# A change to a kernel

A Trainium2 kernel in Tile. Each change is traced through the code before it is run; then its result is given, and at the end why.

## The inputs

From the reference program:

~~~python
D_MODEL = 2048
BATCH = 1
SEQ = 256
DEPTH = 1
CHUNK = 64
D_MIX = D_MODEL
FOX_HEAD_DIM = 128
FOX_WIDTH = D_MIX // 2
FOX_HEADS = FOX_WIDTH // FOX_HEAD_DIM
Q_BLOCK = 128
MLSTM_HEAD_DIM = 256
MLSTM_WIDTH = D_MIX - FOX_WIDTH
MLSTM_HEADS = MLSTM_WIDTH // MLSTM_HEAD_DIM
CONV_K = 4
PEER_HEADS = 8
N_KEYS = 128
N_EXPERTS = N_KEYS * N_KEYS
PEER_TOPK = 16
PEER_QDIM = 256
PEER_TOKEN_BLOCK = 128
RMS_EPS = 1e-6
N_MOD = 6
kernel_name = "hybrid_fox_mlstm_peer_block"
_drawn_inputs = setup_inputs
def setup_inputs(seed: int = 0) -> dict:
    key = jax.random.key(seed)
    ks = jax.random.split(key, 24)
    n = jax.random.normal
    L = DEPTH
    in_cols = 3 * FOX_WIDTH + FOX_HEADS + 4 * MLSTM_WIDTH + 2 * MLSTM_HEADS
    return {
        "x": n(ks[0], (BATCH, SEQ, D_MODEL), jnp.float32),
        "c": n(ks[1], (BATCH, D_MODEL), jnp.float32),
        "w_ada": n(ks[2], (L, D_MODEL, N_MOD * D_MODEL), jnp.float32) * (0.5 * D_MODEL ** -0.5),
        "b_ada": n(ks[3], (L, N_MOD * D_MODEL), jnp.float32) * 0.02,
        "norm1_gain": 1.0 + 0.02 * n(ks[4], (L, D_MODEL), jnp.float32),
        "norm2_gain": 1.0 + 0.02 * n(ks[5], (L, D_MODEL), jnp.float32),
        "w_in": n(ks[6], (L, D_MODEL, in_cols), jnp.float32) * D_MODEL ** -0.5,
        "fox_f_bias": 3.0 + 0.1 * n(ks[7], (L, FOX_HEADS), jnp.float32),
        "fox_q_gain": 1.0 + 0.02 * n(ks[8], (L, FOX_HEAD_DIM), jnp.float32),
        "fox_k_gain": 1.0 + 0.02 * n(ks[9], (L, FOX_HEAD_DIM), jnp.float32),
        "mlstm_conv_w": n(ks[10], (L, CONV_K, 2 * MLSTM_WIDTH), jnp.float32) * CONV_K ** -0.5,
        "mlstm_conv_b": 0.02 * n(ks[11], (L, 2 * MLSTM_WIDTH), jnp.float32),
        "mlstm_i_bias": -1.0 + 0.1 * n(ks[12], (L, MLSTM_HEADS), jnp.float32),
        "mlstm_f_bias": 3.0 + 0.1 * n(ks[13], (L, MLSTM_HEADS), jnp.float32),
        "mlstm_head_gain": 1.0 + 0.02 * n(ks[14], (L, MLSTM_WIDTH), jnp.float32),
        "w_out": n(ks[15], (L, D_MIX, D_MODEL), jnp.float32) * D_MIX ** -0.5,
        "peer_w_query": n(ks[16], (L, D_MODEL, PEER_HEADS * PEER_QDIM), jnp.float32) * D_MODEL ** -0.5,
        "peer_sub_keys_1": n(ks[17], (L, N_KEYS, PEER_QDIM // 2), jnp.float32) * (PEER_QDIM // 2) ** -0.5,
        "peer_sub_keys_2": n(ks[18], (L, N_KEYS, PEER_QDIM // 2), jnp.float32) * (PEER_QDIM // 2) ** -0.5,
        "peer_expert_down": n(ks[19], (L, N_EXPERTS, D_MODEL), jnp.float32) * D_MODEL ** -0.5,
        "peer_expert_up": n(ks[20], (L, N_EXPERTS, D_MODEL), jnp.float32) * PEER_HEADS ** -0.5,
    }
def setup_inputs(seed=0):
    import zlib
    import numpy as np
    out = dict(_drawn_inputs(seed))
    spreads = {}
    factors = {'b_ada': 3.353,
     'norm1_gain': 8.0,
     'norm2_gain': 6.42,
     'fox_f_bias': 8.0,
     'fox_q_gain': 8.0,
     'fox_k_gain': 8.0,
     'mlstm_conv_b': 200.0,
     'mlstm_i_bias': 200.0,
     'mlstm_f_bias': 64.0,
     'mlstm_head_gain': 200.0,
     'mlstm_conv_w': 8.0}
    for name, (base, spread) in spreads.items():
        noise = np.random.default_rng([zlib.crc32(name.encode()), seed]).standard_normal(out[name].shape)
        drawn = base * np.exp(spread * noise) if base else spread * noise
        out[name] = __import__('jax').numpy.asarray(drawn.astype(out[name].dtype))
    for name, factor in factors.items():
        out[name] = (out[name] * factor).astype(out[name].dtype)
    return out
~~~

## The kernel

This version passes the check below. Parts that the changes do not touch are left out, as marked.

~~~python
from contextlib import ExitStack
import concourse.bass as bass
import concourse.tile as tile
from concourse import mybir
from concourse._compat import with_exitstack
F32 = mybir.dt.float32
F32R = mybir.dt.float32r
BF16 = mybir.dt.bfloat16
I32 = mybir.dt.int32
U32 = mybir.dt.uint32
AF = mybir.ActivationFunctionType
ALU = mybir.AluOpType
AX = mybir.AxisListType
PSUM = bass.MemoryType.PSUM
DRAM = bass.MemoryType.DRAM
P = 128
D = 2048
KD = D // P
T = 256
NT = T // P
EPS = 1e-6
NEG = -3.0e38
# ... lines 23 to 25 left out
FOX_H = 8
ML_H = 4
PEER_H = 8
TOPK = 16
R_F, R_B, R_I = 0, 32, 64
NNORM = 2 * FOX_H
GROUPS = (2, 4, 4, 4, 2)
LOOK = 7
MSTEP = (4, 5, 7, 9)
FSTEP = (12, 13, 15, 16, 17, 18, 19, 20)
GATES_AT = (3, 5, 7)
RATES = (0.5, 1.5, 1.2, 1.5, 0.8)
SPARE = 6
KU = 12
FY = D - KU * P
P_WEIGHTS, P_MIXERS, P_NORM = 300, 300, 200
class InOrder:
    def __init__(self, tc, engine):
        self.tc, self.engine = tc, engine
    def __getattr__(self, name):
        f = getattr(self.engine, name)
        def call(*args, **kwargs):
            return self.tc.keep_in_program_order(f(*args, **kwargs))
        return call
class AllInOrder:
    def __init__(self, tc, nc):
        for name in ("vector", "scalar", "tensor", "gpsimd", "sync"):
            setattr(self, name, InOrder(tc, getattr(nc, name)))
@with_exitstack
def hybrid_block(ctx: ExitStack, tc: tile.TileContext, x, c, wada, cst, shp, wst, wg, wmv, wfv,
                 wmo, wout, wq, down, up, upr, out):
    nc = tc.nc
    const = ctx.enter_context(tc.tile_pool(name="const", bufs=1))
    ring = ctx.enter_context(tc.tile_pool(name="ring", bufs=4))
    small = ctx.enter_context(tc.tile_pool(name="small", bufs=2))
    psum = ctx.enter_context(tc.tile_pool(name="psum", bufs=4, space=PSUM))
    dram = ctx.enter_context(tc.tile_pool(name="dram", bufs=1, space=DRAM))
    def bank(shape, tag="ps"):
        return psum.tile(shape, F32, tag=tag, name=tag)
    loads = [0]
    def load(src, shape, tag=None):
        loads[0] += 1
        t = ring.tile(shape, F32, tag=tag or ("raw", "rawb")[loads[0] % 2], name="raw", bufs=2)
        nc.sync.dma_start(t, src)
        return t
    def split(src, hi, lo):
        nc.scalar.activation(hi, src, AF.Copy)
        nc.vector.tensor_tensor(lo, src, hi.bitcast(F32), op=ALU.subtract)
    def weights(src, shape, pri=P_WEIGHTS, raw=None):
        if raw is None:
            raw = load(src, shape)
        hi = ring.tile(shape, F32R, tag="hi", name="whi", bufs=2)
        lo = ring.tile(shape, F32R, tag="lo", name="wlo", bufs=2)
        with tc.high_priority(offset=pri):
            nc.scalar.activation(hi, raw, AF.Copy)
            nc.vector.tensor_tensor(lo, raw, hi.bitcast(F32), op=ALU.subtract)
        return hi, lo
    pending = []
    credit = [0.0]
    rate = [0.0]
    spare = [False]
    def some_ada():
        credit[0] += rate[0]
        while pending and credit[0] >= 1:
            credit[0] -= 1
            ada(*pending.pop(0))
    ones = const.tile([P, P], F32, name="ones")
    nc.vector.memset(ones, 1.0)
    mod = const.tile([P, 6 * KD], F32, name="mod")
    xt = const.tile([P, KD, T], F32, name="xt")
    hs = const.tile([P, 2, KD, T], F32R, tag="hs", name="hs")
    hh, hl = hs[:, 0], hs[:, 1]
    pa = tc.tile_pool(name="pa", bufs=1)
    pool_a = pa.__enter__()
    cb = const.tile([P, D], F32, name="cb")
    sq = [ring.tile([P, 8, T], F32, tag=tag, name="sq", bufs=2) for tag in ("hi", "lo")]
# ... lines 102 to 105 left out
    cs = const.tile([P, C_END], F32, name="cs")
    nc.sync.dma_start(cs, cst)
    sh = const.tile([P, 2 * P], F32, name="sh")
# ... lines 109 to 111 left out
    identb = const.tile([P, P], BF16, name="identb")
    nc.vector.tensor_copy(identb, ident)
    maskb = const.tile([P, P], BF16, name="maskb")
    eps = const.tile([P, 1], F32, name="eps")
    nc.vector.memset(eps, EPS)
    one = const.tile([P, 1], F32, name="one")
    nc.vector.memset(one, 1.0)
    wide = const.tile([P, 2 * NNORM], F32, name="wide")
    nc.vector.memset(wide, 0.0)
    nc.vector.memset(wide[:, NNORM:NNORM + 1], 1.0)
    nid = const.tile([P, FOX_H], F32R, name="nid")
    nc.vector.tensor_scalar(nid, ident[:, 0:FOX_H], -1.0, None, op0=ALU.mult)
    identw = const.tile([P, P], F32R, name="identw")
    nc.vector.tensor_copy(identw, ident)
    identr = identw[:NNORM, 0:NNORM]
    sel = const.tile([P, ML_H], F32R, name="sel")
    nc.vector.tensor_tensor(sel, ident[:, R_I:R_I + ML_H], ident[:, R_B:R_B + ML_H], op=ALU.subtract)
    qgain = const.tile([P, 1], F32, name="qgain")
    nc.vector.tensor_scalar(qgain, cs[:, C_FQ:C_FQ + 1], float(P) ** -0.5, None, op0=ALU.mult)
    mask = pool_a.tile([P, P], F32, tag="w", name="mask", bufs=2)
# ... lines 132 to 137 left out
    def early(m, k):
        t = pool_a.tile([P, D], F32, tag="x8", name="early", bufs=8)
        nc.sync.dma_start(t, wada[m, k])
        return t
    def ada(m, k, raw=None):
        last = SCALE1 < m < GATE2 and k == KD - 1
        if raw is None:
            raw = early(m, k) if spare[0] else load(wada[m, k], [P, D])
        col = m * KD + k
        nc.vector.scalar_tensor_tensor(raw, raw, 1.0, cb, op0=ALU.mult, op1=ALU.mult,
                                       accum_out=mod[:, col:col + 1])
        if last:
# ... lines 150 to 155 left out
    def x8(name, dt=F32):
        return pool_a.tile([P, 8, T], dt, tag="x8", name=name, bufs=8)
    def rinv(ms):
        rt = small.tile([P, NT], F32, tag="rt", name="rt")
        nc.scalar.activation(rt, ms, AF.Sqrt, bias=eps, scale=1.0 / D)
        nc.vector.reciprocal(rt, rt)
        row = bank([P, T], "at")
        for t in range(NT):
            nc.tensor.matmul(row[:, t * P:(t + 1) * P], rt[:, t:t + 1].to_broadcast([P, P]), ident,
                             start=True, stop=True)
        return row
    plan = [("a", k, 0) for k in range(GROUPS[0])]
    ahead, end = GROUPS[0], 0
    for i, size in enumerate(GROUPS):
        end += size
        more = GROUPS[i + 1] if i + 1 < len(GROUPS) else 0
        for n in range(4):
            for j in range(size // 2):
                plan.append(("w", n, (end - size) // 2 + j))
                step = n * (size // 2) + j + 1
                while ahead < end + more and (ahead - end + 1) * 2 * size <= step * more + 2:
                    plan.append(("a", ahead, 0))
                    ahead += 1
    issued = {}
    issue = [0]
    def fetch(j):
        kind, a, b = plan[j]
        if kind == "a":
            issued[j] = (early(SHIFT1, a), early(SCALE1, a))
        else:
            issued[j] = load(wst[a, b], [P, 2, 1024])
    def run_ahead(i, look):
        cost = 0
        for j in range(i, len(plan)):
            cost += 2 if plan[j][0] == "a" else 1
            if cost > look:
                break
            if j >= issue[0]:
                fetch(j)
                issue[0] = j + 1
    def ahead_done(i):
        return all(kind == "w" for kind, *_ in plan[i:])
    def norm(sums):
        for n in (2, 1):
            nc.vector.tensor_tensor(sums[:, 0:n], sums[:, 0:n], sums[:, n:2 * n], op=ALU.add)
        ms = bank([P, T], "at")
        nc.tensor.matmul(ms, ones, sums[:, 0], start=True, stop=True)
        r = pool_a.tile([P, T], F32, tag="h", name="r", bufs=2)
        nc.scalar.activation(r, ms, AF.Sqrt, bias=eps, scale=1.0 / D)
        nc.vector.reciprocal(r, r)
        return r
# ... lines 207 to 217 left out
    def first_mod(k, tiles):
# ... lines 219 to 222 left out
        sc = small.tile([P, 2], F32, tag="sc", name="sc", bufs=4)
# ... lines 224 to 232 left out
    part = [None]
    def columns(n, kp, raw):
        k0 = max(sum(GROUPS[:i]) for i in range(len(GROUPS)) if sum(GROUPS[:i]) <= 2 * kp)
        k1 = min(sum(GROUPS[:i + 1]) for i in range(len(GROUPS)) if sum(GROUPS[:i + 1]) > 2 * kp)
        if 2 * kp == k0:
            part[0] = [bank([P, 2, T], "at" if n % 2 else "ps") for _ in range(4)]
        o = part[0]
        native = n == 3
        if not native:
            wh, wl = weights(None, [P, 2, 1024], 0, raw)
        for kk in range(2):
            k = 2 * kp + kk
            for b in range(8):
                ob = o[b // 2][:, b % 2]
                cols = slice(b * P, (b + 1) * P)
                flags = dict(start=(k == k0 and b % 2 == 0), skip_group_check=True)
                ends = k == k1 - 1 and b % 2 == 1
                if native:
                    nc.tensor.matmul(ob, raw[:, kk, cols], xt[:, k], stop=ends, **flags)
                    continue
                nc.tensor.matmul(ob, wh[:, kk, cols], hh[:, k], stop=False, **flags)
# ... lines 254 to 256 left out
        if 2 * kp + 2 == k1:
            if k0 == 0:
                dst[n] = x8("qk")
            for i in range(4):
                d = dst[n][:, 2 * i:2 * i + 2]
                if k0 == 0:
                    nc.scalar.activation(d, o[i], AF.Copy)
                else:
                    nc.vector.tensor_tensor(d, d, o[i], op=ALU.add)
    pending += [(m, k) for m in (GATE1, SHIFT2, SCALE2) for k in range(KD)]
    for i, (kind, a, b) in enumerate(plan):
        run_ahead(i, LOOK)
        if kind == "w" and ahead_done(i):
            rate[0] = RATES[0]
            spare[0] = True
            some_ada()
        if kind == "a":
            first_mod(a, issued.pop(i))
        else:
            columns(a, b, issued.pop(i))
    mq, mk, fq, fk = dst
    def gemm_p(src, rh, rl, w=None):
        wh, wl = w or weights(src, [P, KD, P])
        some_ada()
        o = bank([P, T])
        for k in range(KD):
            nc.tensor.matmul(o, wh[:, k], rh(k), start=(k == 0), stop=False)
            nc.tensor.matmul(o, wh[:, k], rl(k), start=False, stop=False)
            nc.tensor.matmul(o, wl[:, k], rh(k), start=False, stop=(k == KD - 1))
        return o
    def h_hi(k):
        return hh[:, k]
    def h_lo(k):
        return hl[:, k]
# ... lines 291 to 323 left out
    zs = [pool_a.tile([P, T], F32R, name=f"z{i}") for i in range(2)]
    split(z, *zs)
    def conv(b):
        x1 = (mq if b < 8 else mk)[:, b % 8]
        acc = pool_a.tile([P, T], F32, tag="h", name="cacc", bufs=2)
        w = [cs[:, C_CW + 4 * b + j:C_CW + 4 * b + j + 1] for j in range(4)]
        nc.scalar.activation(acc, x1, AF.Identity, bias=cs[:, C_CB + b:C_CB + b + 1], scale=w[3])
        for j in (2, 1, 0):
            d = 3 - j
            nc.vector.scalar_tensor_tensor(acc[:, d:], x1[:, :T - d], w[j], acc[:, d:], op0=ALU.mult,
                                           op1=ALU.add)
        nc.scalar.activation(x1, acc, AF.Silu)
    def normalisers(squares, count, size):
# ... lines 337 to 346 left out
        rs = [pool_a.tile([NNORM, T], F32R, tag=f"r{i}", name=f"r{i}", bufs=2) for i in range(2)]
        split(rn, *rs)
        yield rs
    def squared(src):
        sq = pool_a.tile([P, T], F32, tag="fsq", name="fsq", bufs=2)
        nc.scalar.activation(sq, src, AF.Square)
        return sq
    def norm_row(rn, j):
        o = bank([P, T], "at")
        for i in range(2):
            nc.tensor.matmul(o, identr[:, j:j + 1].to_broadcast([NNORM, P]), rn[i], start=(i == 0), stop=(i == 1))
        return o
    def transposed(w):
        tp = bank([P, 3, P], "at")
        nc.tensor.transpose(tp[:, 0], w[:, 0, 0:P], ident)
        nc.tensor.transpose(tp[:, 1], w[:, 1, 0:P], ident)
        nc.tensor.transpose(tp[:, 2], w[:, 1, P:T], ident)
        wt = pool_a.tile([P, 3, P], F32, bufs=3, tag="wt", name="wt")
        nc.scalar.activation(wt, tp, AF.Copy)
        return wt
    def weighted(o, v, wt):
        nc.tensor.matmul(o, v[0], wt[:, 0:2], start=True, stop=False, skip_group_check=True)
        nc.tensor.matmul(o[:, P:T], v[1], wt[:, 2], start=False, stop=True, skip_group_check=True)
    def mlstm(h):
        w = pool_a.tile([P, NT, T], F32, bufs=2, tag="w", name="w")
        for t in range(NT):
# ... lines 373 to 379 left out
            mm = small.tile([P, 4], F32, tag="mm", name="mm", bufs=4)
# ... lines 381 to 403 left out
    def mlstm_norm():
        rn = next(mnorm)
        for h in range(ML_H):
            rb = norm_row(rn, h)
            for j in range(2):
                b = 2 * h + j
                nc.vector.scalar_tensor_tensor(mq[:, b], rb, cs[:, C_HG + b:C_HG + b + 1], mq[:, b],
                                               op0=ALU.mult, op1=ALU.mult)
    mv = pool_a.tile([P, NT, 1024], F32, tag="x8", name="mv", bufs=8)
    fv = pool_a.tile([P, NT, 1024], F32, tag="x8", name="fv", bufs=8)
    cath = [None, None]
    catl = [None, None]
    def fox(h):
        w = pool_a.tile([P, NT, T], F32, bufs=2, tag="w", name="w")
        for t in range(NT):
# ... lines 419 to 427 left out
            mm = small.tile([P, 4], F32, tag="mm", name="mm", bufs=4)
# ... lines 429 to 440 left out
    def fox_norm(h):
        if h == 0:
            rn_fox.append(next(fnorm))
        for d, j, gain in ((fq, h, qgain), (fk, FOX_H + h, cs[:, C_FK:C_FK + 1])):
            rb = norm_row(rn_fox[0], j)
            nc.vector.scalar_tensor_tensor(d[:, h], rb, gain, d[:, h], op0=ALU.mult, op1=ALU.mult)
    rn_fox = []
    def gemm_o():
        cath[1], catl[1] = x8("mh", F32R), x8("ml", F32R)
        gate = []
        for b in range(8):
            o = gemm_p(wmo[b], h_hi, h_lo)
            nc.scalar.activation(xt[:, 8 + b], o, AF.Copy)
            gate.append(b)
            if b in GATES_AT:
                for b in gate:
                    e = xt[:, 6 + b % 2]
                    nc.scalar.activation(e, xt[:, 8 + b], AF.Sigmoid)
                    nc.vector.tensor_tensor(mq[:, b], mq[:, b], e, op=ALU.mult)
                    split(mq[:, b], cath[1][:, b], catl[1][:, b])
                gate = []
            yield
    def steps():
        for ch in range(2):
            yield from gemm_t(wmv, mv, ch)
        for ch in range(2):
            yield from gemm_t(wfv, fv, ch)
        yield from gemm_o()
    def mlstm_head(h):
        mlstm(h)
        next(mnorm)
        next(mnorm)
    todo = {i: [] for i in range(24)}
    for h in range(ML_H):
        todo[h] += [(conv, b) for b in (2 * h, 2 * h + 1, 8 + 2 * h, 9 + 2 * h)] + [(next, fnorm)] * 4
        todo[MSTEP[h]].append((mlstm_head, h))
    todo[MSTEP[3] + 1].append((mlstm_norm,))
    for h in range(FOX_H):
        todo[FSTEP[h] - 5].append((fox_norm, h))
        todo[FSTEP[h]].append((fox, h))
    cath[0], catl[0] = x8("fh", F32R), x8("fl", F32R)
    for i, _ in enumerate(steps()):
        rate[0] = RATES[1 + i // 8]
        spare[0] = i < SPARE
        with tc.high_priority(offset=P_MIXERS):
            for f, *a in todo[i]:
                f(*a)
    rate[0] = RATES[4]
    for i in range(2):
        nc.sync.dma_start(xt[:, i * 8:(i + 1) * 8], x[:, i * 8:(i + 1) * 8])
    def add_squares(sums, src, first):
        sq = pool_a.tile([P, T], F32, tag="fsq", name="fsq", bufs=2)
        nc.scalar.activation(sums if first else sq, src, AF.Square)
        if not first:
            nc.vector.tensor_tensor(sums, sums, sq, op=ALU.add)
    sums = pool_a.tile([P, T], F32, tag="h", name="sums", bufs=2)
    for b in range(KD):
        o = gemm_p(wout[b], lambda k: cath[k // 8][:, k % 8], lambda k: catl[k // 8][:, k % 8])
        g = mod[:, GATE1 * KD + b:GATE1 * KD + b + 1]
        with tc.high_priority(offset=P_NORM):
            nc.vector.scalar_tensor_tensor(xt[:, b], o, g, xt[:, b], op0=ALU.mult, op1=ALU.add)
            add_squares(sums, xt[:, b], b == 0)
        if b == KD - 4:
            table = small.tile([P, 1], F32, tag="rt", name="table")
            nc.scalar.activation(table, sums[:, 0:1], AF.Sqrt)
    while pending:
        ada(*pending.pop(0))
    QUERIES = 2 * PEER_H
    qraw = [load(wq[u], [P, KD, P], ("rawb", "raw")[u // 2]) for u in range(4)]
    hf = const.tile([P, KD, T], F32, tag="hs", name="hf")
    with tc.high_priority(offset=P_NORM):
        ms = bank([P, NT], "at")
        for t in range(NT):
            nc.tensor.matmul(ms[:, t:t + 1], sums[:, t * P:(t + 1) * P], ones[:, 0:1], start=True, stop=True)
        r = rinv(ms)
        for k in range(KD):
            a = mod[:, SCALE2 * KD + k:SCALE2 * KD + k + 1]
            sh2 = mod[:, SHIFT2 * KD + k:SHIFT2 * KD + k + 1]
            nc.vector.scalar_tensor_tensor(hf[:, k], xt[:, k], a, r, op0=ALU.mult, op1=ALU.mult)
            nc.scalar.activation(hf[:, k], hf[:, k], AF.Identity, bias=sh2)
    def gate2_ada(k, raw):
        ada(GATE2, k, raw)
        if k in (KD - 1, KU - 1):
            cols = slice(KU, KD) if k == KD - 1 else slice(0, KU)
            gate2 = mod[:, GATE2 * KD:][:, cols]
            nc.vector.tensor_tensor(gate2, gate2, cs[:, C_ADA + GATE2 * KD:C_ADA + (GATE2 + 1) * KD][:, cols],
                                    op=ALU.add)
    def query_block(u):
        o = bank([P, T])
        for k in range(KD):
            nc.tensor.matmul(o, qraw[u][:, k], hf[:, k], start=(k == 0), stop=(k == KD - 1))
        if 2 <= u and len(qraw) < QUERIES:
            qraw.append(load(wq[len(qraw)], [P, KD, P], "raw"))
        return o
    later_mods = list(range(KU, KD)) + list(range(KU))
    early_mods = []
    def early_mod(tag):
        k = later_mods.pop(0)
        raw = ring.tile([P, D], F32, tag=tag, name="araw", bufs=2)
        nc.sync.dma_start(raw, wada[GATE2, k])
        early_mods.append((k, raw))
    nc = AllInOrder(tc, nc)
    for tag in ("hi", "hi", "lo", "lo"):
        early_mod(tag)
    qo = [query_block(0)]
    for tag in ("hi", "hi", "lo"):
        gate2_ada(*early_mods.pop(0))
        early_mod(tag)
    qo.append(query_block(1))
    while early_mods:
        gate2_ada(*early_mods.pop(0))
    pa.__exit__(None, None, None)
    pb = ctx.enter_context(tc.tile_pool(name="pb", bufs=2))
    pg = ctx.enter_context(tc.tile_pool(name="pg", bufs=2))
    pk_cm = tc.tile_pool(name="pk", bufs=2)
    pk = pk_cm.__enter__()
    ht = [pg.tile([P, D], F32, tag=f"ht{t}", name=f"ht{t}", bufs=1) for t in range(NT)]
    def by_tokens(t, j):
        tp = bank([P, 4, P], "at")
        for i in range(4):
            nc.tensor.transpose(tp[:, i], hf[:, 4 * j + i, t * P:(t + 1) * P], ident)
        nc.scalar.activation(ht[t][:, j * 512:(j + 1) * 512], tp.rearrange("p i t -> p (i t)"), AF.Copy)
    HK = PEER_H * TOPK
    def top16(src, vals, idx, n):
        nc.vector.max(out=vals[:, 0:8], in_=src)
        nc.vector.max_index(out=idx[:, 0:8], in_max=vals[:, 0:8], in_values=src)
        scr = pk.tile([P, n], F32, tag="tk", name="tk")
        nc.vector.match_replace(out=scr, in_to_replace=vals[:, 0:8], in_values=src, imm_value=NEG)
        nc.vector.max(out=vals[:, 8:16], in_=scr)
        nc.vector.max_index(out=idx[:, 8:16], in_max=vals[:, 8:16], in_values=scr)
    ki = [pk.tile([P, PEER_H, 2, TOPK], U32, bufs=1, name=f"ki{t}") for t in range(NT)]
    vs = [pk.tile([P, PEER_H, TOPK], F32, bufs=1, name=f"vs{t}") for t in range(NT)]
    pos = [pk.tile([P, PEER_H, TOPK], U32, bufs=1, name=f"pos{t}") for t in range(NT)]
    NC = TOPK + (TOPK - 1) * 8
    def keys(h, t, ss):
        v = pk.tile([P, 2, TOPK], F32, tag="kv", name="kv")
        for half in range(2):
            top16(ss[:, half], v[:, half], ki[t][:, h, half], P)
        cand = pk.tile([P, NC], F32, tag="cand", name="cand")
        nc.vector.tensor_scalar(cand[:, 0:TOPK], v[:, 1], v[:, 0, 0:1], None, op0=ALU.add)
        nc.vector.tensor_tensor(cand[:, TOPK:].rearrange("p (a b) -> p a b", b=8),
                                v[:, 0, 1:, None].to_broadcast([P, TOPK - 1, 8]),
                                v[:, 1, None, 0:8].to_broadcast([P, TOPK - 1, 8]), op=ALU.add)
        top16(cand, vs[t][:, h], pos[t][:, h], NC)
    slots = pk.tile([P, TOPK], BF16, bufs=1, name="slots")
    nc.scalar.activation(slots, iota[:, 0:TOPK], AF.Copy)
    later = [pg.tile([P, PEER_H, 2, P], F32, tag="q", name="later") for _ in range(NT)]
    sp = [None]
    def query(u):
        o = qo[u] if u < 2 else query_block(u)
        qs = pk.tile([P, T], F32, tag="qs", name="qs")
        nc.scalar.activation(qs, o, AF.Copy)
        return qs
    def scores(u, qs):
        h, half = divmod(u, 2)
        if half == 0:
            sp[0] = bank([P, NT, 2, P], "at")
        key = cs[:, C_K1 + half * P:C_K1 + (half + 1) * P]
        for t in range(NT):
            nc.tensor.matmul(sp[0][:, t, half], qs[:, t * P:(t + 1) * P], key, start=True, stop=True)
        if half:
            for t in range(NT):
                nc.scalar.activation(later[t][:, h], sp[0][:, t], AF.Copy)
    est = [pg.tile([P, 3, P], F32, bufs=1, name=f"est{t}") for t in range(NT)]
    ev = [pb.tile([P, 3, PEER_H, TOPK], F32, name=f"e{t}", bufs=1) for t in range(NT)]
    idx = [pb.tile([P, HK], U32, name=f"idx{t}", bufs=1) for t in range(NT)]
    dots = [pg.tile([P, HK], F32, bufs=1, name=f"dots{t}") for t in range(NT)]
    def flat(tile, h0, h1):
        return tile[:, h0:h1].rearrange("p h k -> p (h k)")
    def chosen(t, h0, h1):
        n = h1 - h0
        pf = pos[t][:, h0:h1]
        pu = pk.tile([P, 2, TOPK], U32, tag="pu", name="pu")
        nc.vector.tensor_scalar(pu[:, :n], pf, 3, None, op0=ALU.logical_shift_right)
        ab = pk.tile([P, 2, 2, TOPK], BF16, tag="ab", name="ab")
        a, b = ab[:, :n, 0], ab[:, :n, 1]
        nc.vector.tensor_scalar(a, pu[:, :n], -1.0, 0.0, op0=ALU.add, op1=ALU.max)
        nc.vector.scalar_tensor_tensor(b, a, 1.0, a, op0=ALU.is_ge, op1=ALU.add)
        nc.vector.scalar_tensor_tensor(b, b, -8.0, pf, op0=ALU.mult, op1=ALU.add)
        lk = pk.tile([P, 4, TOPK, TOPK], BF16, tag="lk", name="lk")
        full = [P, 2 * n, TOPK, TOPK]
        nc.vector.tensor_tensor(lk[:, :2 * n], ab[:, :n].rearrange("p h i k -> p (h i) k")[:, :, :, None].to_broadcast(full),
                                slots[:, None, None, :].to_broadcast(full), op=ALU.is_equal)
        nc.vector.tensor_tensor(lk[:, :2 * n], lk[:, :2 * n],
                                ki[t][:, h0:h1].rearrange("p h i j -> p (h i) j")[:, :, None, :].to_broadcast(full),
                                op=ALU.mult)
        for h in range(n):
            nc.vector.reduce_sum(ev[t][:, 0:2, h0 + h], lk[:, 2 * h:2 * h + 2], axis=AX.X)
        nc.vector.scalar_tensor_tensor(idx[t][:, h0 * TOPK:h1 * TOPK], flat(ev[t][:, 0], h0, h1), float(P),
                                       flat(ev[t][:, 1], h0, h1), op0=ALU.mult, op1=ALU.add)
        ready.extend((t, k) for k in range(h0 * TOPK, h1 * TOPK))
        ready.sort()
    ready, flight = [], []
    homes = ["hi", "lo"]
    turn = [0]
    def issue():
        while ready:
            tag = homes[turn[0] % len(homes)]
            if sum(f[0] == tag for f in flight) == 2:
                return
            turn[0] += 1
            t, k = ready.pop(0)
            u = ring.tile([P, D], F32, tag=tag, name="rows", bufs=2)
            nc.gpsimd.indirect_dma_start(u, None, down, bass.IndirectOffsetOnAxis(ap=idx[t][:, k:k + 1], axis=0))
            flight.append((tag, t, k, u))
    def dot(n=1):
        for _ in range(n):
            if not flight:
                return
            _, t, k, u = flight.pop(0)
            nc.vector.scalar_tensor_tensor(u, u, 1.0, ht[t], op0=ALU.mult, op1=ALU.mult,
                                           accum_out=dots[t][:, k:k + 1])
            issue()
    def softmax(t):
        g = ev[t][:, 2]
        nc.vector.tensor_tensor(g, vs[t], vs[t][:, :, 0:1].to_broadcast([P, PEER_H, TOPK]), op=ALU.subtract)
        nc.scalar.activation(g, g, AF.Exp)
        gs = pk.tile([P, PEER_H], F32, tag="gs", name="gs")
        nc.vector.reduce_sum(gs, g, axis=AX.X)
        nc.vector.reciprocal(gs, gs)
        nc.vector.tensor_tensor(g, g, gs[:, :, None].to_broadcast([P, PEER_H, TOPK]), op=ALU.mult)
    def turned(t, parts):
        if 2 in parts:
            w = flat(ev[t][:, 2], 0, PEER_H)
            nc.scalar.activation(dots[t], dots[t], AF.Gelu)
            nc.vector.tensor_tensor(w, w, dots[t], op=ALU.mult)
        ep = bank([P, len(parts), P], "at")
        for i, p in enumerate(parts):
            nc.tensor.transpose(ep[:, i], flat(ev[t][:, p], 0, PEER_H), ident)
        nc.scalar.activation(est[t][:, parts[0]:parts[-1] + 1], ep, AF.Copy)
    TB = 16
    HB = P // TB
    gd = dram.tile([16, P, T, 8], F32, name="gd")
    kept = []
    GK = 4
    ones_at = {}
    def first_ones(tb, engine=None):
        half, t0 = divmod(tb * TB, P)
        if 2 * HB - 4 <= tb < 2 * HB - 2:
            o1 = px.tile([P, TB, P], F32, name="o1")
        else:
            o1 = (ring, pg)[tb % 2].tile([P, TB, P], F32, tag=("lo", "o1")[tb % 2], name="o1", bufs=2)
        if engine is None:
            for tl in range(TB):
                t = t0 + tl
                nc.scalar.activation(o1[:, tl], iota, AF.Abs, bias=est[half][:, 0, t:t + 1], scale=-1.0)
            nc.scalar.activation(o1, o1, AF.Relu, scale=-1.0, bias=one)
        else:
            engine.tensor_tensor(o1, iota[:, None, :].to_broadcast([P, TB, P]),
                                 est[half][:, 0, t0:t0 + TB, None].to_broadcast([P, TB, P]), op=ALU.is_equal)
        ones_at[tb] = o1
    def gates(tb):
        if not kept:
            kept.append(const.tile([P, GK, T, 8], F32, tag="hs", name="kept"))
        stage = pg.tile([P, 16 - GK, TB, 8], F32, tag="q", name="stage")
        ts = slice(tb * TB, (tb + 1) * TB)
        half, t0 = divmod(tb * TB, P)
        col = est[half]
        o1 = ones_at.pop(tb)
        for t8 in range(0, TB, 8):
            o2 = pg.tile([P, 8, P], F32, tag="o2", name="o2")
            for tl in range(8):
                t = t0 + t8 + tl
                if half:
                    nc.vector.tensor_scalar(o2[:, tl], iota, col[:, 1, t:t + 1], col[:, 2, t:t + 1],
                                            op0=ALU.is_equal, op1=ALU.mult)
                else:
                    nc.scalar.activation(o2[:, tl], iota, AF.Abs, bias=col[:, 1, t:t + 1], scale=-1.0)
            if not half:
                nc.scalar.activation(o2, o2, AF.Relu, scale=-1.0, bias=one)
                for tl in range(8):
                    t = t0 + t8 + tl
                    nc.scalar.activation(o2[:, tl], o2[:, tl], AF.Copy, scale=col[:, 2, t:t + 1])
                out_of_psum()
            for t4 in range(0, 8, 4):
                gp = bank([P, 4, P], "at")
                for i in range(4):
                    nc.tensor.matmul(gp[:, i], o1[:, t8 + t4 + i], o2[:, t4 + i], start=True, stop=True)
                full.append((gp, stage, tb, t8 + t4))
            if half:
                out_of_psum()
    full = []
    def out_of_psum():
        while full:
            gp, stage, tb, to = full.pop(0)
            g = gp.rearrange("p t (g e) -> p t g e", e=8)
            nc.scalar.activation(stage[:, :, to:to + 4, :].rearrange("p g t e -> p t g e"), g[:, :, GK:], AF.Copy)
            t = tb * TB + to
            nc.scalar.activation(kept[0][:, :, t:t + 4, :].rearrange("p g t e -> p t g e"), g[:, :, :GK], AF.Copy)
            if to == TB - 4:
                nc.sync.dma_start(gd[GK:, :, tb * TB:(tb + 1) * TB, :].rearrange("g p t e -> p g t e"), stage)
    def head_scores(h):
        qs = [query(2 * h)]
        qs.append(query(2 * h + 1))
        scores(2 * h, qs[0])
        if h == 0:
            for j in range(4):
                by_tokens(0, j)
        scores(2 * h + 1, qs[1])
    def head(t, h):
        keys(h, t, later[t][:, h])
        chosen(t, h, h + 1)
        issue()
    def waiting(t):
        return sum(r[0] == t for r in ready)
    head_scores(0)
    head(0, 0)
    head_scores(1)
    homes[:] = ["rawb", "hi", "lo"]
    head(1, 0)
    head_scores(2)
    for j in range(4):
        by_tokens(1, j)
    head_scores(3)
    behind = [(0, 1), (0, 2), (1, 1), (0, 3), (0, 4), (1, 2), (0, 5), (0, 6), (1, 3), (0, 7)]
    for i, (t, h) in enumerate(behind):
        while t == 0 and waiting(0) > 2:
            dot()
        head(t, h)
        if i < 2:
            head_scores(4 + 2 * i)
            head_scores(5 + 2 * i)
        if i == 1:
            homes[:] = ["raw", "rawb", "hi", "lo"]
    softmax(0)
    turned(0, [0, 1])
    while flight[0][1] == 0:
        dot()
        if sum(f[1] == 0 for f in flight) + waiting(0) == 8:
            homes[:] = ["raw", "rawb", "hi"]
    turned(0, [2])
    for tb in (0, 1):
        first_ones(tb)
    head(1, 4)
    dot(4)
    gates(0)
    first_ones(2)
    head(1, 5)
    dot(4)
    first_ones(3)
    for h in (6, 7):
        head(1, h)
        dot(4)
    softmax(1)
    turned(1, [0, 1])
    pk_cm.__exit__(None, None, None)
    px_cm = tc.tile_pool(name="px", bufs=2)
    px = px_cm.__enter__()
    todo = len(flight) + len(ready) - 12
    for tb in range(1, HB):
        dot(todo // (HB - 1))
        gates(tb)
        first_ones(tb + 3)
    out_of_psum()
    for tb in range(HB + 3, HB + 6):
        first_ones(tb)
    AHEAD = 7
    left = [(t, k) for t in range(NT) for k in range(HK)]
    coming = []
    ended = []
    def fetch_rows():
        if left:
            t, k = left.pop(0)
            u = pr.tile([P, FY], F32, tag="r2", name="rows2", bufs=AHEAD)
            nc.gpsimd.indirect_dma_start(u, None, upr, bass.IndirectOffsetOnAxis(ap=idx[t][:, k:k + 1], axis=0))
            coming.append((t, k, u))
    def take_rows():
        if coming:
            t, k, u = coming.pop(0)
            w = flat(ev[t][:, 2], 0, PEER_H)[:, k:k + 1]
            if k == 0:
                nc.vector.tensor_scalar(acc[t], u, w, None, op0=ALU.mult)
            else:
                nc.vector.scalar_tensor_tensor(acc[t], u, w, acc[t], op0=ALU.mult, op1=ALU.add)
            fetch_rows()
            if k == HK - 1:
                ended.append(t)
    while flight:
        dot()
        if len(ready) == 4:
            homes[:] = ["raw", "rawb"]
    turned(1, [2])
    steps = [(b, q) for b in range(P // 4) for q in range(KU // 4)]
    loaded = [load(up[b, q], [P, 4, 512]) for b, q in steps[:4]]
    ready_w = []
    def prepare(s):
        third = s % 3 == 2
        hi, lo = [(pg if third else ring).tile([P, 4, 512], F32R, tag=tag, name="w" + tag, bufs=1 if third else 2)
                  for tag in (("ht0", "ht1") if third else ("hi", "lo"))]
        for i in (0, 2):
            nc.scalar.activation(hi[:, i:i + 2], loaded[s][:, i:i + 2], AF.Copy)
        ready_w.append((hi, lo))
    def prepare_low(s, i):
        hi, lo = ready_w[s]
        ii = slice(2 * i, 2 * i + 2)
        nc.vector.tensor_tensor(lo[:, ii], loaded[s][:, ii], hi[:, ii].bitcast(F32), op=ALU.subtract)
    for tb in range(HB, 2 * HB):
        gates(tb)
        if tb in (HB + 1, HB + 3):
            first_ones(2 * HB - 2 + (tb - HB) // 2, nc.vector)
        if tb == HB + 4:
            prepare(0)
            for i in range(2):
                prepare_low(0, i)
    px_cm.__exit__(None, None, None)
    pr = ctx.enter_context(tc.tile_pool(name="pr", bufs=1))
    acc = [pr.tile([P, FY], F32, name=f"acc{t}") for t in range(NT)]
    o = [bank([P, 2, T], "ps" if i < 4 else "at") for i in range(KU // 2)]
    gt = {i: kept[0][:, i] for i in range(GK)}
    def add_rows(t):
        ts = slice(t * P, (t + 1) * P)
        tp = bank([P, 4, P], "at")
        for i in range(4):
            nc.tensor.transpose(tp[:, i], acc[t][:, i * P:(i + 1) * P], ident)
        for i in range(4):
            k = KU + i
            nc.vector.scalar_tensor_tensor(xt[:, k, ts], tp[:, i], mod[:, GATE2 * KD + k:GATE2 * KD + k + 1],
                                           xt[:, k, ts], op0=ALU.mult, op1=ALU.add)
    def group(g):
        if GK <= g < 16:
            gt[g] = pg.tile([P, T, 8], F32, tag="q", name="g")
            nc.sync.dma_start(gt[g], gd[g])
    def gated(b):
        j = (b % 2) * 4
        wf = pg.tile([P, 4, T], F32, tag="o2", name="wf")
        nc.scalar.activation(wf, gt[b // 2][:, :, j:j + 4].rearrange("p t j -> p j t"), AF.Copy)
        w = pg.tile([P, 2, 4, T], F32R, tag="o1", name="w2")
        split(wf, w[:, 0], w[:, 1])
        return w
    w = gated(0)
    for _ in range(AHEAD):
        fetch_rows()
    prepare(1)
    for i in range(2):
        prepare_low(1, i)
    for g in (GK, GK + 1):
        group(g)
    due = [0.0]
    mods = []
    ends = []
    def take_due():
        due[0] += NT * HK / (len(steps) - 6) / 3
        while due[0] >= 1 and (coming or left):
            due[0] -= 1
            take_rows()
    for s, (b, q) in enumerate(steps):
        if s + 4 < len(steps):
            loaded.append(load(up[steps[s + 4]], [P, 4, 512]))
        if s + 2 < len(steps):
            prepare(s + 2)
        take_due()
        for i in range(2):
            if s + 2 < len(steps):
                prepare_low(s + 2, i)
            take_due()
        if q == 0 and b + 1 < P // 4:
            after = gated(b + 1)
            if b % 2 and b // 2 + 2 > GK + 1:
                group(b // 2 + 2)
        if b % 3 == 0 and q == 0 and later_mods:
            k = later_mods.pop(0)
            mods.append((s + 2, k, load(wada[GATE2, k], [P, D])))
        if mods and mods[0][0] == s:
            gate2_ada(*mods.pop(0)[1:])
        vh, vl = ready_w[s]
        for i in range(4):
            ob = o[2 * q + i // 2][:, i % 2]
            cols = slice(i * P, (i + 1) * P)
            for j in range(4):
                flags = dict(start=(b == 0 and j == 0 and i % 2 == 0), skip_group_check=True)
                nc.tensor.matmul(ob, vh[:, j, cols], w[:, 0, j], stop=False, **flags)
                flags["start"] = False
                nc.tensor.matmul(ob, vh[:, j, cols], w[:, 1, j], stop=False, **flags)
                nc.tensor.matmul(ob, vl[:, j, cols], w[:, 0, j],
                                 stop=(b == P // 4 - 1 and j == 3 and i % 2 == 1), **flags)
        while ended:
            ends.append((s + 3, ended.pop(0)))
        if ends and (ends[0][0] <= s or s == len(steps) - 1):
            add_rows(ends.pop(0)[1])
        if q == KU // 4 - 1:
            w = after
    while ends:
        add_rows(ends.pop(0)[1])
    for k in range(KD):
        if k < KU:
            nc.vector.scalar_tensor_tensor(xt[:, k], o[k // 2][:, k % 2], mod[:, GATE2 * KD + k:GATE2 * KD + k + 1],
                                           xt[:, k], op0=ALU.mult, op1=ALU.add)
        if k % 2:
            nc.sync.dma_start(out[:, k - 1:k + 1], xt[:, k - 1:k + 1])
def layouts(inputs):
    import numpy as np
    a = {k: np.asarray(v) for k, v in inputs.items()}
    f = np.ascontiguousarray
    def percol(v):
        return v.reshape(-1, P).T
    def blocks(w):
        return f(w.reshape(KD, P, -1, P).transpose(2, 1, 0, 3))
    def chunks(w):
        return f(w.reshape(4, 4, P, -1, 512).transpose(3, 0, 2, 1, 4))
    w_in = a["w_in"][0]
    o = {}
    o["x"] = f(a["x"][0].T.reshape(KD, P, T).transpose(1, 0, 2))
    o["c"] = f(a["c"])
    o["wada"] = f(a["w_ada"][0].T.reshape(6, KD, P, D))
    cst = np.zeros((P, C_END), np.float32)
    cst[:, C_ADA:C_N1] = percol(a["b_ada"][0])
    cst[:, C_N1:C_N2] = percol(a["norm1_gain"][0])
    cst[:, C_N2:C_CW] = percol(a["norm2_gain"][0])
    cst[:, C_CW:C_CB] = a["mlstm_conv_w"][0].reshape(4, 16, P).transpose(2, 1, 0).reshape(P, 64)
    cst[:, C_CB:C_HG] = percol(a["mlstm_conv_b"][0])
    cst[:, C_HG:C_FQ] = percol(a["mlstm_head_gain"][0])
    cst[:, C_FQ] = a["fox_q_gain"][0]
    cst[:, C_FK] = a["fox_k_gain"][0]
    cst[R_F:R_F + FOX_H, C_GB] = a["fox_f_bias"][0]
    cst[R_B:R_B + ML_H, C_GB] = a["mlstm_f_bias"][0]
    cst[R_I:R_I + ML_H, C_GB] = a["mlstm_i_bias"][0]
    cst[:, C_K1:C_K2] = a["peer_sub_keys_1"][0].T
    cst[:, C_K2:C_END] = a["peer_sub_keys_2"][0].T
    o["cst"] = cst
    shp = np.zeros((P, 3 * P), np.float32)
    shp[:, 0:P] = np.eye(P)
    shp[:, P:2 * P] = np.arange(P)
    shp[:, 2 * P:] = np.triu(np.full((P, P), -1e30), 1)
    o["shp"] = shp
    qk = np.concatenate([w_in[:, 3080:5128], w_in[:, 0:2048]], 1)
    o["wst"] = f(qk.reshape(8, 2, P, 4, 1024).transpose(3, 0, 2, 1, 4))
    wg = np.zeros((D, P), np.float32)
    wg[:, R_F:R_F + FOX_H] = w_in[:, 3072:3080]
    wg[:, R_I:R_I + ML_H] = w_in[:, 7176:7180]
    wg[:, R_B:R_B + ML_H] = w_in[:, 7180:7184]
    o["wg"] = f(wg.reshape(KD, P, P).transpose(1, 0, 2))
    o["wmv"] = chunks(w_in[:, 5128:6152])
    o["wfv"] = chunks(w_in[:, 2048:3072])
    o["wmo"] = blocks(w_in[:, 6152:7176])
    o["wout"] = blocks(a["w_out"][0])
    o["wq"] = blocks(a["peer_w_query"][0])
    o["down"] = f(a["peer_expert_down"][0])
    up = a["peer_expert_up"][0]
    o["up"] = f(up[:, :KU * P].reshape(P, 32, 4, KU // 4, 512).transpose(1, 3, 0, 2, 4))
    o["upr"] = f(up[:, KU * P:])
    return o
def kernel(**inputs):
    import numpy as _np
    import concourse.bacc as _bacc
    import concourse.tile as _tile
    from concourse import mybir as _mybir
    from concourse.bass_utils import run_bass_kernel_spmd as _run
    nc = _bacc.Bacc("TRN2", target_bir_lowering=False, num_devices=1)
    arrays, args = {}, {}
    for name, a in layouts(inputs).items():
        arrays[f"in_{name}"] = a
        args[name] = nc.dram_tensor(f"in_{name}", a.shape, _mybir.dt.from_np(a.dtype), kind="ExternalInput").ap()
    args["out"] = nc.dram_tensor("out_0", (P, KD, T), F32, kind="ExternalOutput").ap()
    with _tile.TileContext(nc) as tc:
        hybrid_block(tc, **args)
    r = _run(nc, [arrays], core_ids=[0])
    got = r.results[0]["out_0"]
    return _np.ascontiguousarray(got.transpose(1, 0, 2).reshape(D, T).T)[None]
~~~

## The check

Each version is built for the chip and then run in the instruction-level simulator with its race detector on. The run must end, and the outputs must be finite and agree with the reference within bounds. A version can fail by a data race, a semaphore race, a deadlock, NaN or inf, wrong values, a read of memory that it has not written, or a refusal by the build. The simulator fills memory that was never written with NaN and refuses most reads of bytes that still belong to an earlier tile. Tile gives a tile its slot at its first write; tiles of one tag take their slots in the order in which the code first writes them, while other ready work may be reordered; a deadlock over slots is found when the kernel is built.

## Change 1, to the kernel above

~~~diff
--- before.py
+++ after.py
@@ -584,7 +584,7 @@
         top16(cand, vs[t][:, h], pos[t][:, h], NC)
     slots = pk.tile([P, TOPK], BF16, bufs=1, name="slots")
     nc.scalar.activation(slots, iota[:, 0:TOPK], AF.Copy)
-    later = [pg.tile([P, PEER_H, 2, P], F32, tag="q", name="later") for _ in range(NT)]
+    later = [pg.tile([P, PEER_H, 2, P], F32, tag=f"q{t}", name="later", bufs=1) for t in range(NT)]
     sp = [None]
     def query(u):
         o = qo[u] if u < 2 else query_block(u)
@@ -692,7 +692,7 @@
     def gates(tb):
         if not kept:
             kept.append(const.tile([P, GK, T, 8], F32, tag="hs", name="kept"))
-        stage = pg.tile([P, 16 - GK, TB, 8], F32, tag="q", name="stage")
+        stage = pg.tile([P, 16 - GK, TB, 8], F32, tag=f"q{tb % 2 if tb >= HB else 0}", name="stage", bufs=1)
         ts = slice(tb * TB, (tb + 1) * TB)
         half, t0 = divmod(tb * TB, P)
         col = est[half]
@@ -743,6 +743,22 @@
         issue()
     def waiting(t):
         return sum(r[0] == t for r in ready)
+    halves = [0]
+    def first_half():
+        of_first = sum(f[1] == 0 for f in flight) + waiting(0)
+        if halves[0] == 0 and of_first == 8:
+            homes[:] = ["raw", "rawb", "hi"]
+            halves[0] = 1
+        if halves[0] == 1 and of_first == 0:
+            halves[0] = 2
+            turned(0, [2])
+            for tb in range(4):
+                first_ones(tb)
+            for tb in range(HB):
+                gates(tb)
+                if tb + 4 < HB:
+                    first_ones(tb + 4)
+            out_of_psum()
     head_scores(0)
     head(0, 0)
     head_scores(1)
@@ -752,47 +768,26 @@
     for j in range(4):
         by_tokens(1, j)
     head_scores(3)
-    behind = [(0, 1), (0, 2), (1, 1), (0, 3), (0, 4), (1, 2), (0, 5), (0, 6), (1, 3), (0, 7)]
+    behind = [(t, h) for t in range(NT) for h in range(1, PEER_H)]
     for i, (t, h) in enumerate(behind):
-        while t == 0 and waiting(0) > 2:
+        while waiting(t) > (2, 8)[t] or (t and waiting(0)):
             dot()
+            first_half()
         head(t, h)
         if i < 2:
             head_scores(4 + 2 * i)
             head_scores(5 + 2 * i)
         if i == 1:
             homes[:] = ["raw", "rawb", "hi", "lo"]
-    softmax(0)
-    turned(0, [0, 1])
-    while flight[0][1] == 0:
-        dot()
-        if sum(f[1] == 0 for f in flight) + waiting(0) == 8:
-            homes[:] = ["raw", "rawb", "hi"]
-    turned(0, [2])
-    for tb in (0, 1):
-        first_ones(tb)
-    head(1, 4)
-    dot(4)
-    gates(0)
-    first_ones(2)
-    head(1, 5)
-    dot(4)
-    first_ones(3)
-    for h in (6, 7):
-        head(1, h)
-        dot(4)
+        if (t, h) == (0, PEER_H - 1):
+            softmax(0)
+            turned(0, [0, 1])
     softmax(1)
     turned(1, [0, 1])
     pk_cm.__exit__(None, None, None)
     px_cm = tc.tile_pool(name="px", bufs=2)
     px = px_cm.__enter__()
-    todo = len(flight) + len(ready) - 12
-    for tb in range(1, HB):
-        dot(todo // (HB - 1))
-        gates(tb)
-        first_ones(tb + 3)
-    out_of_psum()
-    for tb in range(HB + 3, HB + 6):
+    for tb in range(HB, HB + 6):
         first_ones(tb)
     AHEAD = 7
     left = [(t, k) for t in range(NT) for k in range(HK)]
@@ -858,7 +853,7 @@
                                            xt[:, k, ts], op0=ALU.mult, op1=ALU.add)
     def group(g):
         if GK <= g < 16:
-            gt[g] = pg.tile([P, T, 8], F32, tag="q", name="g")
+            gt[g] = pg.tile([P, T, 8], F32, tag=f"q{g % 2}", name="g", bufs=1)
             nc.sync.dma_start(gt[g], gd[g])
     def gated(b):
         j = (b % 2) * 4
~~~

### Trace

1. The hunks in diff order.
 - `later` moves from one tag `q` (two slots) to `q0` and `q1`, with `bufs=1`.
 - `stage` in `gates` uses `q0` for tb 0..7 and `q{tb % 2}` for tb 8..15.
 - `halves` and `first_half` are new. They change `homes`, then call `turned(0, [2])`, `first_ones(0..7)`, `gates(0..7)` and `out_of_psum()`.
 - `behind` becomes all (0,1..7), then all (1,1..7). The wait loop calls `dot()` and then `first_half()`.
 - `softmax(0)` and `turned(0, [0, 1])` move inside the loop. The old drain of tile 0 and the `gates` interleave are removed.
 - `first_ones` for tb 8..13 now follows the opening of `px`.
 - `group` uses `q{g % 2}`.

2. Tags `q0` and `q1`. The slot size is 8*2*128*4 = 8192 B for `later`, 12*16*8*4 = 6144 B for `stage`, and 256*8*4 = 8192 B for `group`. Two slots of 8192 B remain, as before, so space does not grow. The first `stage` in `q0` needs the last read of `later[0]`, which is `keys` in head(0,7). `first_half` reaches `gates` only when `of_first == 0`. If that falls in the (1,1) trip, head(0,7) is earlier in the code. Tile 1's `later[1]` keeps `q1` until head(1,7), and the first `q1` stage is tb = 9, after the loop. This closes, given the trip, which step 5 settles.

3. When does `halves[0] == 0 and of_first == 8` first hold? It has to be counted from the first rows.
 - head(0,0) makes 16 rows ready with homes hi, lo. Four are issued (hi, lo, hi, lo), `turn` = 4, and 12 wait.
 - Homes become rawb, hi, lo. head(1,0) adds 16 rows of tile 1. Its `issue()` looks at 4 % 3 = 1, `hi`, which has two in flight, and returns.
 - Trip i = 0, (0,1), has `waiting(0)` = 12, so the loop runs. Dot 1 issues hi (11 wait). Dot 2 issues lo and rawb (9). Dot 3 issues hi (8). Dot 4 issues lo and rawb (6), giving six in flight. Dots 5 to 8 issue one each: 5, 4, 3, 2.
 - After dot 8, flight holds 6 rows of tile 0 and 2 wait, so `of_first` = 8.

 `first_half()` is called right after that dot. It sets `homes` to raw, rawb, hi and `halves[0] = 1` in the very first trip, not at the last eight rows of tile 0.

4. What does the early switch do to `raw`? In trip 0, `issue()` in head(0,1) can take `raw` tiles while `qraw[8]` and `qraw[9]` hold its two slots. Their readers are `query_block(8)` and `query_block(9)`, later in the code on the tensor engine. Those matmuls wait for nothing on DVE beyond work already placed. The later load of `wq[10]` waits for a dot on DVE in trip 1, whose head 2 needs only a score block already made. That chain has no cycle if order is kept per engine. The body of `keep_in_program_order` is not printed, so nothing rests on it here.

5. What happens to `homes` afterwards? At the end of trip i = 1 the line `homes[:] = ["raw", "rawb", "hi", "lo"]` runs. `halves[0]` is already 1, so the only line in `first_half` that takes `lo` out can never run again. In the t = 0 trips the loop stops at `waiting(0)` of at most 2 with rows still in flight, so `of_first` is not 0 there.
 In trip (1,1) the loop runs until `waiting(0)` is 0 and `waiting(1)` is at most 8. With eight slots, the last row of tile 0 is dotted when 8 rows of tile 1 are in flight and 8 wait. `of_first` is then 0 and the first half of the gates is emitted. That confirms the trip assumed in step 2, while `homes` still holds `lo`.

6. Does `lo` jam in that first half? `first_ones(0)` takes ring tag `lo`, behind two `lo` rows of tile 1. Those rows are dotted later on DVE, and their gathers were issued earlier. The dots need `ht[1]`, written before, and the heads of tile 1 need only `later[1]`. For half 0, `gates` uses ACT, PE and the sync DMA, never DVE. So o1(0), o1(2), o1(4) and o1(6) pass in turn, and `lo` rows behind them wait only for gates(4) and gates(6). This first half closes.

7. The same question for the second half. Before head(1,7), `waiting(1)` is 8 with 8 in flight. The head adds 16 rows, making 24 ready; all four homes are full, so none is issued. Then `for tb in range(HB, HB + 6): first_ones(tb)` places o1(8) and o1(10) in ring tag `lo`; o1(9) and o1(11) go to `pg`, and o1(12) and o1(13) to `px`.
 The `lo` order is now: row L1, row L2, o1(8), o1(10). Nothing in `issue()` counts the o1 tiles, because it tests only `sum(f[0] == tag for f in flight) == 2`.

8. Next comes `while flight: dot()`. `homes` shrinks to raw, rawb only at `len(ready) == 4`, that is, after about 20 of the 24 rows have been issued. Round robin over four homes gives about five of those the tag `lo`. The first of them, L3, is the fifth `lo` tile of that sequence, so it must take o1(8)'s slot.
 - o1(8) is last read by the matmuls of `gates(8)`, emitted after `turned(1, [2])`.
 - For half 1, `gates` builds `o2` with `nc.vector.tensor_scalar(... col[:, 1, t:t + 1], col[:, 2, t:t + 1] ...)`, where `col` is `est[1]`.
 - `est[1][:, 2]` comes from `turned(1, [2])`, which applies Gelu to all of `dots[1]`.
 - `dots[1]` includes the column of L3, written by its `dot`, which needs L3's gather, which needs o1(8)'s slot.

 The loop closes: L3 → gates(8) → turned(1,[2]) → dot of L3 → L3. It is a data cycle as well as an engine-order one, so no reordering opens it.

9. Could L3 be placed before o1(8)? Tiles of one tag are first written in code order, and o1(8) is written by ACT from `first_ones(8)`, earlier in the code. L1 and L2 are released by DVE dots, so o1(8) and o1(10) do get their slots, and L3 then stalls. The Trainium skill's page on debugging hangs names an unsatisfiable set of dependencies as a first cause of a kernel hang, and this is one.

10. Remaining places. `group` alternates q0 and q1 with g: GK = 4 takes q0 and 5 takes q1, behind stages 14 and 15. At `group(6)` in step b = 3, gt[4] is still to be read by `gated(8)` and `gated(9)`. However, `b // 2 + 2` is 3 there and fails `> GK + 1`. `group(6)` comes at b = 9, after `gated(10)`, and gt[4] was last read by `gated(9)`. That closes. Operands and engines of the moved calls are unchanged.

11. Weighing. The early firing of `of_first == 8` is fixed by counts and not by timing. It leaves `lo` among the homes, and step 8's cycle follows on every schedule. A slot cycle is found while the kernel is built, before any value exists. The forecast is a deadlock over the `lo` slots.

Verdict before the run: it deadlocks (chance of passing: 4 in 100).

### Result

The version deadlocked.

~~~text
DeadlockException: Deadlock detected!
Tile rows_7885 (needed by I-7888, InstDMACopy from kernel.py::48) is waiting for a slot of tag 'lo' of pool 'ring' (bufs=2); all of that tag's slots are held by o1_7761, o1_7797.
Tile rows_7930 (needed by I-7933, InstDMACopy from kernel.py::48) is waiting for a slot of tag 'raw' of pool 'ring' (bufs=2); all of that tag's slots are held by rows_7890, rows_7910.
Tile rows_7935 (needed by I-7938, InstDMACopy from kernel.py::48) is waiting for a slot of tag 'rawb' of pool 'ring' (bufs=2); all of that tag's slots are held by rows_7895, rows_7915.
Tile rows_7940 (needed by I-7943, InstDMACopy from kernel.py::48) is waiting for a slot of tag 'hi' of pool 'ring' (bufs=2); all of that tag's slots are held by rows_7900, rows_7920.
If the tiles on a line above must be live at the same time, raise bufs= for their tag or give some of them another tag.
  line 989, in kernel: with _tile.TileContext(nc) as tc:
~~~

## Trying a fix

Steps 3, 5, 7 and 8 found it: `rows_7885` is L3, and `o1_7761` and `o1_7797` are o1(8) and o1(10), holding both `lo` slots. The count of 8 must be acted on only after head(0,7), so that `lo` leaves `homes` for good.

~~~diff
--- before.py
+++ after.py
@@ -773,5 +773,6 @@
         while waiting(t) > (2, 8)[t] or (t and waiting(0)):
             dot()
-            first_half()
+            if t:
+                first_half()
         head(t, h)
         if i < 2:
~~~

Trip (1,1) starts with `of_first` at 26. After 18 dots it is 8, and `lo` leaves `homes` before any row of tile 1 is issued. Eight dots later it is 0, with six rows of tile 1 in flight, none in `lo`, and 10 waiting, so the loop is still running. The o1 tiles then have `lo` alone. No space is added. The remaining risk is a fault in the moved gates that the deadlock hid. Chance of passing: 87 in 100.

The patched version passed the check.

The pass confirms that `lo` leaves `homes` in time and that the moved gates hid no second fault in this check; the patched version was not run on a chip. The patch cures the fault for the check. It adds no wait between engines, and keeps every hunk of the change. Only the calls of `first_half` in tile 0's trips are gone, and all that any of them did there was to act on the count of 8 too early. The forecast's counts of 26, 18 and 10 hold when recounted from the printed lines.

## Why change 1 failed

The deciding rule is Tile's: a slot is reused only after the last reader of the tile in it, and tiles of one tag are first written in code order. A row that stands behind o1 tiles holding all of that tag's slots must therefore not feed the gates that free those tiles. In the passing kernel the drop of `lo` stood in a loop after head(0,7), where no more rows of tile 0 could be queued and no later line put `lo` back.

On a chip. The build stops while the instructions are being ordered, so no program exists and nothing reaches a chip.

The trace in hindsight. Step 8 decided it, built on steps 3 and 5, and the run bore it out.

Step 4 is false in "`issue()` in head(0,1) can take `raw` tiles". By then 4 + 10 = 14 rows were issued, `turn` is 14, and 14 % 3 = 2 selects `hi`, which has two in flight, so nothing is issued. Also false is that the load of `wq[10]` "waits for a dot on DVE in trip 1": it is issued in trip 0 by `query_block(8)`, with no row before it in `raw`, and waits for that query's matmuls.

Step 10's "At `group(6)` in step b = 3" names a call that does not happen there: `b // 2 + 2` is 3 at that step, as its next sentence says. None of these touches the verdict.

The counts that carry step 8 hold: eight dots in the first trip, 24 ready rows, 20 issued before `len(ready) == 4`. The patched version keeps the trigger and its count, and lets them act only in tile 1's trips.

To carry over. When a reordering moves a countdown trigger such as `of_first == 8` ahead of the code that queues the remaining work, run the count from the first trip to see whether it fires early, and follow any one-shot state it consumes past later lines that overwrite the same list.
